# Hybrid layer of gated linear attention and differential attention with gated merge

A Trainium2 kernel in Tile, and a series of changes to it. Each change is traced through the code, then its result is given.

The kernel projects 256 tokens of width 2048, runs a gated linear attention branch and a differential attention branch, merges them through gates and writes a normalised output with a residual. Weights stream from HBM and are used in halves: `emit_half` splits each half into `hi_t` and `lo_t`, and `take` hands them in sequence to matmuls that accumulate in PSUM. A joint stage interleaves `block_products`, a seven-product block multiplication, with `others`; there `pinned[0]` keeps the matmuls in program order and `PHASE_AHEAD` lets emission run four halves ahead. Attention work such as `gla_scores` runs as generator tasks that `pump` advances between later halves, with their matmuls queued behind `latest[0]`. Tile generates the semaphores, and pools with fixed slot counts (`big`, `wpool`, `blocks`, later `more`) bound how far the engines run ahead.

## The inputs

The reference program's inputs, by name, type and shape:

~~~text
x: float32 [1, 256, 2048]
pre_norm_g: float32 [1, 2048]
post_norm_g: float32 [1, 2048]
w_in: float32 [1, 2048, 18448]
gla_gk_w2: float32 [1, 16, 1024]
gla_gk_b: float32 [1, 1024]
gla_norm_g: float32 [1, 512]
diff_lambda: float32 [1, 4, 64]
diff_norm_g: float32 [1, 128]
w_branch_a: float32 [1, 2048, 2048]
w_branch_b: float32 [1, 2048, 2048]
w_out: float32 [1, 2048, 2048]
~~~

## The kernel

This version passes the check below. Parts that the changes do not touch are left out, as marked.

~~~python
from contextlib import ExitStack
import concourse.bass as bass
from concourse import mybir
from concourse._compat import with_exitstack
F32 = mybir.dt.float32
F32R = mybir.dt.float32r
BF16 = mybir.dt.bfloat16
U8 = mybir.dt.uint8
AF = mybir.ActivationFunctionType
ALU = mybir.AluOpType
AX = mybir.AxisListType
P = 128
D = 2048
S = 256
KT = D // P
EPS = 1e-6
LAM_INIT = 0.2
LEVELS = (1, 2, 4, 8, 16, 32, 64)
VG = (416, 416, 416, 416, 400)
RANK = 16
AHEAD = 3
PHASE_AHEAD = 4
LANES = 3
X_LOADS = {0: (2, 2), 1: (4, 4), 2: (8, 4), 3: (12, 4)}
ROWS = {"two": 2, "tok": 4, "chan": KT}
WARM = 10
PRODUCTS = (1, 3, 2, 5, 6, 7, 4)
SETS = 10
MERGE = (0, 1, 6, 7)
GLA_GATES = (8, 9)
LEAD = 11
LINKS = {(3, 1): ("a", 0), (2, 0): ("a", 1), (7, 1): ("b", 0), (4, 0): ("b", 1)}
RAWS_AT = ((4, 1, 0), (2, 0, 1), (5, 1, 0))
PAIRS = [(g, pair) for g in range(4) for pair in range(2)]
EARLY = 2
PARTNERED = ((2, 1), (5, 1), (6, 0), (6, 1), (7, 0), (7, 1))
MORE_PARTNERS = ((0, 1, 0), (0, 1, 1), (0, 3, 1), (0, 5, 0))
LEAN = (1, 2, 3, 4, 6, 7, 8, 9)
SPILL_AT = (3, 0, 0)
PACE = {"linear": 1.75, "pairs": 1.75}
BIG = 18
MORE = 16
BRIDGE = 512
PUT_OFF = 6
LATE = (1, 5, 3, 6, 2, 7, 4)
LATE_COLS = ((0, 512), (1536, 1024))
LATE_ORDER = ".....p.p..pp.p.pp.p.p.pp.p.pp" ".pp.pp.p.pp.p.p.pp.p.pp"
BRANCH_COLS = (512, 0)
BRANCH_ORDER = ".p.p.p.p.pp.pp.pp.p.p.p..p"
HALF_SETS = ("ys0", "os0", "os1")
PARTS = ((0, 768, 0), (1024, 1664, 1), (1664, 2048, 0), (768, 1024, 1))
ENDS = ((0, 256, 0), (256, 768, 0), (1536, 2048, 0), (768, 1024, 0))
TURNED = (1024, 1536)
# ... lines 54 to 104 left out
def half_set_steps(name):
    steps = []
    for prod in LATE:
        r = {1: 0, 2: 2}.get(prod)
        steps += [("part", name, prod, h) if r is None else (name, r, h) for h in range(2)]
    return steps
def branch_steps():
    plain = [("y03", r, h) for r in (2, 3) for h in range(2)]
    plain += [(f"y1{g}", r, h) for g in range(2) for r in range(2) for h in range(2)]
    parts = half_set_steps("ys0")
    return [(plain, parts)[n == "p"].pop(0) for n in BRANCH_ORDER]
def late_steps():
    plain = [(f"y1{g}", r, h) for g in (2, 3) for r in range(4) for h in range(2)]
    plain += [(f"o{g}", r, h) for r in range(2) for g in range(2) for h in range(2)]
    parts = half_set_steps("os0") + half_set_steps("os1")
    return [(plain, parts)[n == "p"].pop(0) for n in LATE_ORDER]
@with_exitstack
def hybrid_kernel(ctx: ExitStack, tc, xt, xn, preg, postg, w, w2, gkb, glag, lamv, diffg, ident_d, causal_d, lmask_d, out):
    nc = tc.nc
    pe, act, dve, pool, sp = nc.tensor, nc.scalar, nc.vector, nc.gpsimd, nc.sync
    const = ctx.enter_context(tc.tile_pool(name="const", bufs=1))
    wpool = ctx.enter_context(tc.tile_pool(name="wpool", bufs=3))
    big = ctx.enter_context(tc.tile_pool(name="big", bufs=BIG))
    dram = ctx.enter_context(tc.tile_pool(name="dram", bufs=1, space=bass.MemoryType.DRAM))
    psum = ctx.enter_context(tc.tile_pool(name="psum", bufs=4, space=bass.MemoryType.PSUM))
    joint = ExitStack()
    blocks = joint.enter_context(tc.tile_pool(name="blocks", bufs=2))
    pools = [joint.enter_context(tc.tile_pool(name="first", bufs=2))]
    count = [0]
    def u(shape, name, dtype=F32):
        count[0] += 1
        return big.tile(shape, dtype, tag="u", name=f"{name}_{count[0]}")
    def u2(shape, name, dtype=F32):
        count[0] += 1
        return pools[1].tile(shape, dtype, tag="u2", name=f"{name}_{count[0]}")
    def sm(shape, name, dtype=F32, bufs=2):
        count[0] += 1
        return pools[0].tile(shape, dtype, tag=name, name=f"{name}_{count[0]}", bufs=bufs)
    def t2(shape, name):
        count[0] += 1
        return pools[0].tile(shape, F32, tag="t2", name=f"{name}_{count[0]}", bufs=4 if len(pools) == 1 else 12)
    def spill(t, name):
        count[0] += 1
        d = dram.tile(list(t.shape), t.dtype, name=f"{name}_{count[0]}")
        tc.keep_in_program_order(pool.dma_start(d, t))
        return d
    def fetch(d, name, make, queue=pool):
        t = make(list(d.shape), name, d.dtype)
        tc.keep_in_program_order(queue.dma_start(t, d))
        return t
    def ps(tag):
        count[0] += 1
        return psum.tile([P, 512], F32, tag=tag, name=f"{tag}_{count[0]}")
    def f32(ap):
        return ap.bitcast(F32)
# ... lines 160 to 166 left out
    def halves_of(*keys):
        return [(key, r, h) for key in keys for r in range(len(at[key])) for h in range(2)]
    def heads_order(pairs):
        return halves_of(*(f"{name}{g}{c}" for g, pair in pairs for name in ("dq", "dk") for c in (2 * pair, 2 * pair + 1)))
# ... lines 171 to 177 left out
    def weights(key, r):
        a, size = at[key][r]
        return w[a : a + P * size].rearrange("(p n) -> p n", p=P), size
    def block(s, i, t):
        return weights(f"set{s}", 2 * i + t)[0]
    def link(s, name, t):
        count[0] += 1
        c = blocks.tile([P, 2048], F32, tag="chain", name=f"{name}_{count[0]}", bufs=6)
        i = (pool if s else sp).dma_start(c, block(s, {"a": 0, "b": 3}[name], t))
        if s:
            tc.keep_in_program_order(i)
        chain[s, name, t] = c
# ... lines 190 to 206 left out
    def follow_set(s, prod, t, h):
        c = slice(1024 * h, 1024 * h + 1024)
        def accumulate(name, i):
            tc.keep_in_program_order(pool.dma_start(chain[s, name, i][:, c], block(s, 1, i)[:, c], accum_op=ALU.add))
# ... lines 211 to 213 left out
        if i is not None:
# ... lines 215 to 219 left out
            else:
                tc.keep_in_program_order(add)
    def part_link(s, name, make=u2):
        first, second = {"b": (3, None), "f": (3, 1), "e": (1, 0)}[name]
        for h in range(2):
# ... lines 225 to 250 left out
    def load(j):
# ... lines 252 to 255 left out
        if key == "v3" and r == 0:
            for i in range(2):
                link(0, "a", i)
        count[0] += 1
        alive[0] += 1
        raw = raws[key, r] = wpool.tile([P, 2048], F32, tag="raw", name=f"raw_{count[0]}")
# ... lines 262 to 277 left out
    loaded = [0]
    joint_loads = [False]
    joined_stage = [0]
    alive = [0]
    def load_next(done):
        j = max(loaded[0], done)
        while j < len(seq) and not (len(seq[j]) == 3 and seq[j][2] == 0):
            j += 1
        if j < len(seq) and alive[0] < 3:
            load(j)
            loaded[0] = j + 1
    def emit_half():
# ... lines 290 to 296 left out
        joined = e[0] == "set"
        for link_ in part_links.get(e, ()):
            part_link(*link_)
        if e[0] == "part":
            r = chain[e[1], {3: "b", 7: "f"}.get(e[2], "e"), e[3]]
        else:
            r = emit_set(*e[1:]) if joined else emit_plain(j, *e)
        n = r.shape[1]
        if e[0] in ("o2", "o3") and j + 1 < len(seq):
            make = u if e == ("o3", 1, 0) else u2
            hi_t, lo_t = make([P, 1024], "keep", F32R), make([P, 1024], "keep", F32R)
        elif joined_stage[0] and (j - joined_stage[0]) % 4 == 3:
            hi_t, lo_t = u([P, 1024], "hi", F32R), u([P, 1024], "lo", F32R)
        else:
            hi_t = wpool.tile([P, 1024], F32R, tag="hi", name=f"hi_{j}")
            lo_t = wpool.tile([P, 1024], F32R, tag="lo", name=f"lo_{j}")
        fine = 2 if j < 2 else 1
        cuts = [(n * i // fine, n * (i + 1) // fine) for i in range(fine)]
        if j == 0:
            prep_x(0)
            a, b = cuts[0]
            tc.keep_in_program_order(dve.tensor_copy(hi_t[:, a:b], r[:, a:b]))
            a, b = cuts[1]
            tc.keep_in_program_order(act.activation(hi_t[:, a:b], r[:, a:b], AF.Copy))
        for a, b in cuts:
            if j:
                act.activation(hi_t[:, a:b], r[:, a:b], AF.Copy)
            dve.tensor_tensor(out=lo_t[:, a:b], in0=r[:, a:b], in1=f32(hi_t[:, a:b]), op=ALU.subtract)
        if joined:
            follow_set(*e[1:])
        part_follow(e)
        ready[j] = (e, hi_t, lo_t)
    used = [0]
    def take(key):
        j = used[0]
        used[0] += 1
        while emitted[0] < min(j + 1 + (PHASE_AHEAD if joined_stage[0] else AHEAD), len(seq)):
            emit_half()
        e, hi, lo = ready.pop(j)
        assert key in (e, e[0]), (e, key)
        return hi, lo
    xs = [u([P, 2, 2, S], "xs", F32R) for _ in range(8)]
    preg_s = const.tile([P, KT], F32, name="preg_s")
    xraw = [u([P, 4, S], "xraw") for _ in range(4)]
    def load_x(kt, n, queue=sp):
        tc.keep_in_program_order(queue.dma_start(xraw[kt // 4][:, kt % 4 : kt % 4 + n, :], xt[:, kt : kt + n, :]))
# ... lines 343 to 345 left out
    def x_ops(kt):
        return xs[kt // 2][:, kt % 2, 0, :], xs[kt // 2][:, kt % 2, 1, :]
    def prep_x(kt):
# ... lines 349 to 352 left out
        for i in (
            act.activation(hi, src, AF.Copy, scale=g),
            dve.scalar_tensor_tensor(out=lo, in0=src, scalar=g, in1=f32(hi), op0=ALU.mult, op1=ALU.subtract),
        ):
# ... lines 357 to 359 left out
    def square_x(i):
        src = xraw[i // 2][:, 2 * (i % 2) : 2 * (i % 2) + 2, :].rearrange("p a t -> p (a t)")
        t = t2([P, 512], "xsq") if i else ssum
        tc.keep_in_program_order(act.activation(t, src, AF.Square))
        if i:
            dve.tensor_tensor(out=ssum, in0=ssum, in1=t, op=ALU.add)
    ident = const.tile([P, P], F32, name="ident")
    causal = const.tile([P, 3, P], F32, name="causal")
    lmask = const.tile([P, len(LEVELS) + 2, S], U8, name="lmask")
    gkb_s = const.tile([P, 8], F32, name="gkb_s")
    glag_s = const.tile([P, 4], F32, name="glag_s")
    diffg_s = const.tile([P, 1], F32, name="diffg_s")
    lam_s = sm([P, 4, 64], "lam_s", bufs=1)
    w2_tile = [blocks.tile([P, 8, P], F32, tag="s2h", name="w2_raw", bufs=1).rearrange("p a t -> p (a t)")]
# ... lines 374 to 389 left out
    ones = const.tile([P, P], F32, name="ones")
# ... lines 391 to 396 left out
    rstd = const.tile([P, 2], F32, name="rstd")
    half_rstd = const.tile([P, 2], F32, name="half_rstd")
    minus_half = const.tile([P, 2], F32, name="minus_half")
    minus_rstd = const.tile([P, 2], F32, name="minus_rstd")
    const.tile([P, 22], F32, name="margin")
    rstd_bc = const.tile([P, S], F32, name="rstd_bc")
    neg_lam = const.tile([P, 1], F32, name="neg_lam")
    neg_scale = const.tile([P, 2, 2], F32, name="neg_scale")
    score_scale = const.tile([P, 2], F32, name="score_scale")
    gla_eps = const.tile([P, 2], F32, name="gla_eps")
    neg_diffg = const.tile([P, 1], F32, name="neg_diffg")
    neg_half = const.tile([P, 8], F32, name="neg_half")
    pool.memset(neg_half, -0.5)
    def rsqrt(dst, src):
        pool.tensor_tensor(out=dst, in0=src, in1=neg_half[:, : src.free_size()], op=ALU.pow)
    def norm():
# ... lines 413 to 422 left out
        for m in range(2):
            dve.tensor_scalar(out=neg_scale[:, m], in0=rstd, scalar1=-0.125, scalar2=None, op0=ALU.mult)
        dve.tensor_scalar(out=half_rstd, in0=rstd, scalar1=0.5, scalar2=None, op0=ALU.mult)
        dve.tensor_scalar(out=minus_rstd, in0=rstd, scalar1=-1.0, scalar2=None, op0=ALU.mult)
        dve.tensor_scalar(out=minus_half, in0=rstd, scalar1=-0.5, scalar2=None, op0=ALU.mult)
# ... lines 428 to 445 left out
    def x_pair(kt):
        return xs[kt // 2][:, kt % 2].rearrange("p i t -> p (i t)")
    tasks = []
    ts, heads = {}, {}
    DONE = object()
    done = set()
    latest = [None]
    eager = set()
    def advance(some):
        with tc.issue_after(latest[0]):
            for task in some:
                r = next(task, DONE)
                (eager.add if r == "go" else eager.discard)(task)
                if r is DONE:
                    tasks.remove(task)
    def pump(n=1):
        advance(tasks[:n])
    def pump_eager():
        advance([task for task in tasks[:2] if task in eager])
    beat = [0.0]
    def tick(part):
        if pinned[0] or not ts:
            return
        beat[0] += part
        pace = PACE["pairs" if "out" in done else "linear"]
        if beat[0] > pace - 0.01:
            beat[0] -= pace
            pump(LANES)
    def product(out, pairs, first, last, **kw):
        for n, (lhs, rhs) in enumerate(pairs):
            i = pe.matmul(out, lhs, rhs, start=first and n == 0, stop=last and n == len(pairs) - 1, **kw)
        return i.ins
    def first_joint():
        n = VG[0]
        banks = [[ps(tag), ps(tag)] for tag in ("mm", "bg")]
        for kt in range(KT):
            hi, lo = take("v0")
            a = x_ops(kt)
            for w, parts in ((hi, (0, 1)), (lo, (0,))):
                for g in range(2):
# ... lines 486 to 495 left out
        return banks
    pinned = [False]
    def mm(*args, **kw):
        i = pe.matmul(*args, **kw)
        return tc.keep_in_program_order(i) if pinned[0] else i
    def half_tile(banks, n, q, ops, hi, lo, begin=0):
        for w, parts in ((hi, (0, 1)), (lo, (0,))):
            for j in range(2):
                kt = 2 * q + j
                a = ops(kt)
                for b in range(2):
                    for part in parts:
                        first, last = kt == begin and w is hi and part == 0, kt == KT - 1 and w is lo
                        i = mm(banks[b][:, :n], a[part][:, P * b : P * b + P], w[:, n * j : n * j + n], start=first, stop=last)
            latest[0] = i.ins
            tick(2 / 3 if w is hi else 1 / 3)
    def token_major(key, n, ops, step=1, upto=KT // 2):
        banks = [ps("mm"), ps("mm")]
        for q in range(upto):
            half_tile(banks, n, q, ops, *take(key))
            if not ts:
                pump(step)
        return banks
    def half_channel(o, h, hi, lo):
        turns = [(w, j) for w in (hi, lo) for j in range(8)]
        if h:
            turns.append(turns.pop(7))
        for n, (w, j) in enumerate(turns):
            kt, c = 8 * h + j, slice(P * j, P * j + P)
            if w is hi:
                i = mm(o, hi[:, c], x_pair(kt), start=kt == 0, stop=kt == KT - 1)
            else:
                i = mm(o[:, :S], lo[:, c], x_ops(kt)[0], start=False, stop=False)
            if n == 7:
                latest[0] = i.ins
                tick(2 / 3)
        latest[0] = i.ins
        tick(1 / 3)
    def channel_major(key):
        o = ps("mm")
        for h in range(2):
            half_channel(o, h, *take(key))
        return o[:, :S], o[:, S:]
    def gate(bank, b, dst):
        act.activation(dst, bank, AF.Silu, scale=rstd[:, b : b + 1])
    def split_out(bank, hi, lo, gain):
        act.activation(hi, bank, AF.Copy, scale=gain)
        dve.scalar_tensor_tensor(out=lo, in0=bank, scalar=gain, in1=f32(hi), op0=ALU.mult, op1=ALU.subtract)
    vh, vl = [None] * 4, [None] * 4
    vspill = [None] * 4
    lr = const.tile([P, 2, P], F32, name="lr")
    pool.memset(lr, 0.0)
    ones_r = const.tile([P, P], F32R, name="ones_r")
    def lend(tag, name, dtype=F32):
        count[0] += 1
        return blocks.tile([P, 8, P], dtype, tag=tag, name=f"{name}_{count[0]}", bufs=1).rearrange("p a t -> p (a t)")
    def forget_gate():
# ... lines 553 to 560 left out
        yield
        bank = ps("bg")
        for b in range(2):
            pe.transpose(bank[:, P * b : P * b + P], lr[:, b, :], ident)
        top = t2([P, 512], "lrh").bitcast(F32R)
        lrt = sm([P, S], "lrt", F32R, bufs=1)
        act.activation(top[:, :S], bank[:, :S], AF.Copy)
        for i in (0, 64):
            act.activation(lrt[i : i + 32, :], bank[i : i + 32, :S], AF.Copy)
            r = slice(i + 32, i + 64)
            dve.tensor_tensor(out=lrt[r, :], in0=bank[r, :S], in1=f32(top[r, :S]), op=ALU.subtract)
        yield
        gp.extend(u([P, 2, 4, P], "gp") for _ in range(2))
        for hf in range(2):
            for c in range(2):
                bank = ps("bg")
                for i in range(2):
                    ct = 4 * hf + 2 * c + i
                    o = bank[:, S * i : S * i + S]
                    pe.matmul(o, w2_s[:, P * ct : P * ct + P], lrt, start=True, stop=True)
                for i in range(2):
                    ct = 4 * hf + 2 * c + i
                    act.activation(gp[hf][:, :, 2 * c + i, :], bank[:, S * i : S * i + S].rearrange("p (b t) -> p b t", b=2), AF.Identity, bias=gkb_s[:, ct : ct + 1])
            yield
        e = [lend(tag, "e") for tag in ("r3h", "r3l")]
        z = [t.rearrange("p b c t -> p (b c t)") for t in gp]
        for hf in range(2):
            act.activation(e[hf], z[hf], AF.Abs)
            yield
            act.activation(e[hf], e[hf], AF.Exp, scale=-1.0)
            yield
        for hf in range(2):
            act.activation(e[hf], e[hf], AF.Ln, bias=1.0)
            yield
            dve.scalar_tensor_tensor(out=z[hf], in0=z[hf], scalar=0.0, in1=e[hf], op0=ALU.min, op1=ALU.subtract)
        gp[:] = [spill(t, "gp") for t in gp]
        done.add("gate")
    gp = []
    def evacuate(start, banks, n, lo):
        c0 = start
        while lo < n:
            h, c = c0 // 512, c0 % 512
            m = min(n - lo, 512 - c)
            if c == 0:
                vh[h], vl[h] = u([P, 2, 512], "vh", F32R), u([P, 2, 512], "vl", F32R)
            for b in range(2):
                src, r = banks[b][:, lo : lo + m], rstd[:, b : b + 1]
                hi = vh[h][:, b, c : c + m]
                act.activation(hi, src, AF.Copy, scale=r)
                dve.scalar_tensor_tensor(out=vl[h][:, b, c : c + m], in0=src, scalar=r, in1=f32(hi), op0=ALU.mult, op1=ALU.subtract)
            if c + m == 512:
                vspill[h] = spill(vh[h], "vh"), spill(vl[h], "vl")
            lo += m
            c0 += m
    def first_groups(banks):
        for g in range(2):
            evacuate(VG[0] * g - RANK * g, banks[g], VG[0], RANK * (1 - g))
            if g == 0:
                for b in range(2):
                    for i in range(4):
                        act.activation(lr[:, b, 32 * i : 32 * i + RANK], banks[0][b][:, :RANK], AF.Copy, scale=rstd[:, b : b + 1])
    sums = {}
    put_off = []
    def sum_operands():
        for kt in range(KT):
            x = xraw[kt // 4][:, kt % 4, :]
            act.activation(x, x, AF.Copy, scale=preg_s[:, kt : kt + 1])
            if kt % 4 == 3:
                yield
        temps = []
        for n in range(2):
            count[0] += 1
            temps.append(blocks.tile([P, 2, 8, P], F32, tag="chain", name=f"temp_{count[0]}", bufs=6))
        r1, s2, s4 = (temps[n // 2][:, n % 2] for n in range(3))
        def part(i, j, q):
            return xraw[2 * j + q][:, :, P * i : P * i + P]
        def rows(t, q):
            return t[:, 4 * q : 4 * q + 4]
        def split(name, t):
            hi, lo = (blocks.tile([P, 8, P], F32R, tag=f"{name}{e}", name=f"{name}{e}", bufs=1) for e in "hl")
            act.activation(hi, t, AF.Copy)
            dve.tensor_tensor(out=lo, in0=t, in1=f32(hi), op=ALU.subtract)
            sums[name] = hi, lo
        for q in range(2):
            dve.tensor_tensor(out=rows(r1, q), in0=part(1, 1, q), in1=part(1, 0, q), op=ALU.subtract)
            dve.scalar_tensor_tensor(out=rows(s2, q), in0=rows(r1, q), scalar=-1.0, in1=part(0, 0, q), op0=ALU.mult, op1=ALU.subtract)
        yield
        for q in range(2):
            dve.scalar_tensor_tensor(out=rows(s4, q), in0=rows(s2, q), scalar=-1.0, in1=part(0, 1, q), op0=ALU.mult, op1=ALU.subtract)
        split("s4", s4)
        yield
        split("r1", r1)
        yield
        split("s2", s2)
        def last_sum():
            r3 = temps[1][:, 1]
            for q in range(2):
                dve.tensor_tensor(out=rows(r3, q), in0=part(0, 0, q), in1=part(1, 0, q), op=ALU.subtract)
            split("r3", r3)
        put_off.append(last_sum)
    def late():
        norm_row()
        yield
        lam()
        yield
    tasks.append(load_constants())
    first_groups(first_joint())
    tasks.append(late())
    tasks.append(forget_gate())
    tasks.append(sum_operands())
    start = 2 * VG[0] - RANK
    for g in (2, 3):
        evacuate(start, token_major(f"v{g}", VG[g], x_ops, 2), VG[g], 0)
        start += VG[g]
    while tasks:
        pump()
    gspill = [None] * (2 * SETS)
    def head_part(t, o, o2, scaled):
        act.activation(t, o2, AF.Copy)
        dve.tensor_tensor(out=t, in0=o, in1=t, op=ALU.add)
        if scaled:
            dve.tensor_tensor(out=t, in0=t, in1=rstd_bc, op=ALU.mult)
    def split_spill(t):
        hi = t2([P, 2, S], "dh")
        act.activation(hi.bitcast(F32R), t, AF.Copy)
        dve.tensor_tensor(out=t, in0=t, in1=hi, op=ALU.subtract)
        return spill(hi, "dh"), spill(t, "dl")
    def others():
        banks = [ps("bg"), ps("bg")]
        for q in range(KT // 2):
# ... lines 691 to 695 left out
        for hf in range(2):
            for name in ("k", "q"):
                part = u([P, 2, 4, P], name)
                for c in range(4):
                    o = ps("bg")
                    for h in range(2):
                        half_channel(o, h, *take(f"{name}{hf}{c}"))
                        if h:
# ... lines 704 to 709 left out
                            if c == 3:
                                ts[name, hf] = spill(part, name)
                        yield
        for g, pair in PAIRS[:EARLY]:
# ... lines 714 to 724 left out
    def operand(prod, kt):
        if prod in (1, 2, 4):
            i, j = {1: (0, 0), 2: (0, 1), 4: (1, 1)}[prod]
            return [t[:, P * i : P * i + P] for t in x_ops(8 * j + kt)]
        return [t[:, kt, :] for t in sums[{3: "s4", 5: "r1", 6: "s2", 7: "r3"}[prod]]]
    owed = []
    def settle_owed():
        while owed:
            n, t, name = owed.pop(0)
            gspill[n] = spill(t, name)
    def block_products(s):
        x = ps("mm")
# ... lines 737 to 739 left out
        def right_done(b):
            dst = halves["r"][:, b, :]
            if s in MERGE:
                act.activation(dst, dst, AF.Tanh, scale=minus_half[:, b : b + 1])
            else:
                act.activation(dst, dst, AF.Silu, scale=minus_rstd[:, b : b + 1])
        def left_done(b, src):
            if s in MERGE:
                act.activation(halves["l"][:, b, :], src, AF.Tanh, scale=half_rstd[:, b : b + 1])
            elif s in GLA_GATES:
                gate(src, b, halves["l"][:, b, :])
            else:
                act.activation(halves["l"][:, b, :], src, AF.Copy, scale=rstd[:, b : b + 1])
        for prod in PRODUCTS:
            if prod not in bank:
# ... lines 755 to 798 left out
                            if s + 1 == SETS:
                                settle_owed()
                    yield
    sets = (step for s in range(SETS) for step in block_products(s))
    rest = others()
    pinned[0] = joint_loads[0] = True
    joined_stage[0] = emitted[0]
    fetched = []
    for n, step in enumerate(phase_steps()):
        if n == PUT_OFF:
            put_off.pop()()
        if step == ("set", SETS - 1, 7, 1, 0):
            for hf in range(2):
                fetched.append([fetch(ts[name, hf], name, u) for name in ("q", "k")])
                gp[hf] = fetch(gp[hf], "gp", u)
        next(sets if step[0] == "set" else rest)
    for gen in (sets, rest):
        assert next(gen, DONE) is DONE
    pinned[0] = joint_loads[0] = False
    joined_stage[0] = 0
    joint.close()
    more = ctx.enter_context(tc.tile_pool(name="more", bufs=MORE))
    pools[:] = ctx.enter_context(tc.tile_pool(name="small", bufs=2)), more
    att = [None, None]
    def view(t, off, *dims):
        base = t[:, 0:1] if len(t.shape) == 2 else t.rearrange("p a b c -> p (a b c)")[:, 0:1]
        return bass.AP(base.tensor, base.offset + off, [list(base.ap[0])] + [list(d) for d in dims])
    def gla_scores(hf):
        q, k = fetched[hf]
        if hf:
            yield
        pre = gp[hf]
        aall = u2([P, 3, 2, P], "att")
        a = aall[:, :2]
        ah, al = u2([P, 3, 2, P], "ath", F32R), u2([P, 3, 2, P], "atl", F32R)
        att[hf] = ah, al
        flat3 = "p a h t -> p (a h t)"
        es, eh, el = aall.rearrange(flat3), ah.rearrange(flat3), al.rearrange(flat3)
        pairs = "p (g i t) -> p g i t"
        def add_pairs(dst, src, n):
            dst = dst.rearrange("p (g t) -> p g t", t=n)
            src = src.rearrange(pairs, i=2, t=n)
            dve.tensor_tensor(out=dst, in0=src[:, :, 0, :], in1=src[:, :, 1, :], op=ALU.add)
        flat4 = "p b c t -> p (b c t)"
        own = u2([P, 2, 4, P], "own")
        dve.tensor_tensor(out=own, in0=q, in1=k, op=ALU.mult)
        add_pairs(es[:, :512], own.rearrange(flat4), P)
        decay = u2([P, 1024], "decay")
        act.activation(decay, pre.rearrange(flat4), AF.Exp, scale=1.0 / 16.0)
        yield
        dve.tensor_tensor(out=q, in0=q, in1=decay.rearrange("p (b c t) -> p b c t", b=2, c=4), op=ALU.mult)
        total = pre.rearrange(flat4)
        yield
        for n, m in enumerate(LEVELS):
# ... lines 853 to 867 left out
            if m < LEVELS[-1]:
# ... lines 869 to 872 left out
                dve.tensor_tensor(out=total[:, : 512 // m], in0=pairs_of[:, :, 0], in1=pairs_of[:, :, 1], op=ALU.add)
                act.activation(decay[:, : 512 // m], total[:, : 512 // m], AF.Exp, scale=1.0 / 16.0)
            else:
                last = ((2 * m, segs), (1, m))
# ... lines 877 to 880 left out
            if m == 1:
                yield
                full = ps("bg")
                for o, c in ((full, slice(0, 512)), (bank[:, :S], slice(512, 768))):
                    pe.matmul(o, ones_r, eh[:, c], start=True, stop=False)
                    pe.matmul(o, ones_r, el[:, c], start=False, stop=True)
                dve.copy_predicated(a.rearrange("p b h t -> p (b h t)"), lmask[:, 7:9, :].rearrange("p a t -> p (a t)"), full)
            else:
# ... lines 889 to 908 left out
    def gla_out():
        back = {}
        def bring(n):
            back[n] = [fetch(d, "vback", u) for d in vspill[n]]
        def weigh(n):
            hf, h = n // 2, n % 2
            if h == 0:
                for i in (2 * hf, 2 * hf + 1):
                    oah[i], oal[i] = u2([P, 2, 2, S], "oah", F32R), u2([P, 2, 2, S], "oal", F32R)
            (ah, al), (xh_, xl_) = att[hf], back.pop(n)
            banks = [ps("bg"), ps("bg")]
            trio = lambda i, b: ((ah[:, i, h, :], xh_[:, b, :]), (ah[:, i, h, :], xl_[:, b, :]), (al[:, i, h, :], xh_[:, b, :]))
            product(banks[0], trio(0, 0), True, True)
            product(banks[1], trio(2, 0), True, False)
            product(banks[1], trio(1, 1), False, True)
            ssq = sm([P, 2], "gssq")
            junk = sm([P, 512], "junk", BF16, bufs=1)
# ... lines 926 to 964 left out
    def place(t, d, m, h):
        tc.keep_in_program_order(sp.dma_start(f32(t[64 * h : 64 * h + 64, m]), d[64 * m : 64 * m + 64]))
    scoring = {}
    waiting = [(g, pair) for g in range(4) for pair in range(2)]
    def diff_lane(n):
# ... lines 970 to 980 left out
        def ask():
            if waiting:
                ahead.append(waiting.pop(0))
                missing.extend(("q", "kh", "kl"))
        def arrive():
            if not missing or (*ahead[0], "dk") not in heads:
# ... lines 987 to 1031 left out
        def turned(w):
            bank = ps("bg")
            for i in range(3):
                pe.transpose(bank[:, P * i : P * i + P], w["prob"][0][:, P * i : P * i + P], ident)
            w["wt"] = w["prob"][1]
            act.activation(w["wt"], bank[:, :384], AF.Copy)
# ... lines 1038 to 1058 left out
        def scaled(w):
            for b in range(2):
                act.activation(w["out"][:, b, :], w["out"][:, b, :], AF.Copy, scale=w["scale"][:, b : b + 1])
# ... lines 1062 to 1141 left out
        def split(name, t):
            hi, lo = (t2([P, 4, P], f"{name}{x}") for x in "hl")
            to[name] = hi.bitcast(F32R), lo.bitcast(F32R)
            act.activation(to[name][0], t, AF.Copy)
            dve.tensor_tensor(out=to[name][1], in0=t, in1=hi, op=ALU.subtract)
# ... lines 1147 to 1159 left out
    def diff_heads(g, pair):
        for name in ("dq", "dk"):
            t = t2([P, 2, S], name)
            for c in range(2):
                head_part(t[:, c, :], *channel_major(f"{name}{g}{2 * pair + c}"), name == "dk")
            heads[g, pair, name] = split_spill(t)
    def a_ops(kt):
        h, j = kt // 4, kt % 4
        i = 2 * (h // 2) + j // 2
        return oah[i][:, j % 2, h % 2, :], oal[i][:, j % 2, h % 2, :]
    def b_ops(kt):
        return obh[kt // 4][:, kt % 4, :], obl[kt // 4][:, kt % 4, :]
    m0 = gspill[12:16]
    for g, pair in PAIRS[EARLY:]:
        diff_heads(g, pair)
# ... lines 1175 to 1177 left out
    def first_merged(g, banks):
        for b in range(2):
            t = parts_a[g][:, b, :]
            with tc.high_priority(offset=100):
                dve.scalar_tensor_tensor(out=t, in0=t, scalar=1.0, in1=banks[b], op0=ALU.add, op1=ALU.mult)
    for g in range(4):
        parts_a.append(fetch(m0[g], "part", u))
        banks = token_major(f"y0{g}", 512, a_ops, LANES, 4 if g == 3 else 8)
        if g < 3:
            first_merged(g, banks)
    gb = []
    def settle(q):
        while not {("pair", q // 2, pair) for pair in range(2)} <= done:
            pump(LANES)
# ... lines 1192 to 1194 left out
    def turn(g):
        for _ in range({0: 3}.get(g, 2)):
            yield
        copies = u2([P, 4, S], "copy") if g < 2 else None
        if g < 2:
            turned_f32.append(copies)
        for i in range(2):
# ... lines 1202 to 1209 left out
            if g < 2:
                act.activation(copies[:, 2 * i : 2 * i + 2, :].rearrange("p a t -> p (a t)"), bank, AF.Copy, scale=0.5)
            yield
        done.add(("turn", g))
    late = {}
    def merged(g, banks):
# ... lines 1216 to 1222 left out
        tasks.append(turn(g))
    yc = []
    def ycell(b, g):
        return yc[b][:, 512 * g : 512 * g + 512]
    pg, xres, yg = [], [], {}
    def m_ops(kt):
        return mh[kt // 4][:, kt % 4, :], ml[kt // 4][:, kt % 4, :]
    def cell(b, g):
        if (b, g // 2) not in yg:
            yg[b, g // 2] = u([P, 1024], "yg")
        return yg[b, g // 2][:, 512 * (g % 2) : 512 * (g % 2) + 512]
    ssq = sm([P, 2, 5], "ossq", bufs=1)
    def left(g):
        return any(512 * g == cols[0] for cols in LATE_COLS)
    def square(b, bank, n, i):
        junk = sm([P, 512], "junk", BF16, bufs=1)
        act.activation(junk[:, :n], bank, AF.Square, accum_out=ssq[:, b, i : i + 1])
# ... lines 1240 to 1246 left out
    def gain(b, src, lo, n):
        c = slice(lo % 1024, lo % 1024 + n)
        return dve.tensor_tensor(out=yg[b, lo // 1024][:, c], in0=src, in1=pg[lo // 1024][:, c], op=ALU.mult)
    def subtotal(b, parts):
        r = sm([P, 1], "or", bufs=2)
        dve.tensor_reduce(out=r, in_=ssq[:, b, :parts], op=ALU.add, axis=AX.X)
        dve.tensor_scalar(out=r, in0=r, scalar1=1.0 / D, scalar2=EPS, op0=ALU.mult, op1=ALU.add)
        return r
    def root(b, bank, n, r):
        junk = sm([P, 512], "junk", BF16, bufs=1)
        last = sm([P, 1], "olast", bufs=2)
        act.activation(junk[:, :n], bank, AF.Square, accum_out=last)
        tc.keep_in_program_order(dve.scalar_tensor_tensor(out=r, in0=last, scalar=1.0 / D, in1=r, op0=ALU.mult, op1=ALU.add))
        rsqrt(r, r)
    def send(b, r, parts):
        for lo, up, queue in parts:
            c = slice(lo % 1024, lo % 1024 + up - lo)
            t, x = yg[b, lo // 1024][:, c], xres[b][lo // 1024][:, c]
            tc.keep_in_program_order(dve.scalar_tensor_tensor(out=t, in0=t, scalar=r, in1=x, op0=ALU.mult, op1=ALU.add))
            (sp, act)[queue].dma_start(out[P * b : P * b + P, lo:up], t)
    def half_operand(ops, to, prod, kt):
        if prod in (1, 2, 4):
            i, j = {1: (0, 0), 2: (0, 1), 4: (1, 1)}[prod]
            return [t[:, P * i : P * i + P] for t in ops(4 * j + kt)]
        name = {3: "s4", 5: "r1", 6: "s2", 7: "r3"}[prod]
        while name not in to:
            pump(LANES)
        return [t[:, kt, :] for t in to[name]]
    held = {}
    def half_set(s, ops, to, place, cols):
        x, y, z = ps("bg"), None, None
        left_g, right_g = (c // 512 for c in cols)
        kept = {}
        for prod in LATE:
            if prod == 5:
                y = ps("bg")
            if prod == 2:
                z = ps("bg")
            out = {5: y, 3: y, 2: z}.get(prod, x)
            for h in range(2):
                r = {1: 0, 2: 2}.get(prod)
                hi, lo = take(("part", s, prod, h) if r is None else (s, r, h))
                for w, parts in ((hi, (0, 1)), (lo, (0,))):
                    for j in range(2):
                        kt = 2 * h + j
                        a = half_operand(ops, to, prod, kt)
                        for part in parts:
                            first = prod in (1, 5, 2) and kt == 0 and w is hi and part == 0
                            last = kt == 3 and w is lo
                            i = mm(out, a[part], w[:, 512 * j : 512 * j + 512], start=first, stop=last, skip_group_check=True)
                latest[0] = i.ins
                if h:
                    if prod in (1, 5, 3):
                        kept[prod] = t2([P, 512], f"p{prod}")
                        act.activation(kept[prod], out, AF.Copy)
                    if prod == 6:
                        with tc.high_priority(offset=100):
                            dve.tensor_tensor(out=place(0, right_g), in0=x, in1=kept[3], op=ALU.add)
                    if prod == 2:
                        dve.tensor_tensor(out=place(0, left_g), in0=z, in1=kept[1], op=ALU.add)
                    if prod == 7:
                        with tc.high_priority(offset=100):
                            dve.tensor_tensor(out=place(1, right_g), in0=x, in1=kept[5], op=ALU.add)
                    if prod == 4:
                        if s != "os1":
                            act.activation(place(1, left_g), x, AF.Copy)
                        else:
                            held["x"] = x
                            act.activation(cell(1, left_g)[:, :256], x[:, :256], AF.Copy)
                yield
    def late_plain():
        for g in (2, 3):
            banks = [ps("mm"), ps("mm")]
            for q in range(8):
                half_tile(banks, 512, q, b_ops, *take(f"y1{g}"))
                if g == 2 and q == 3:
                    for i in (2, 3):
                        gb.append(fetch(gspill[i], "gateb", u))
                if put_off and q == 0:
                    put_off.pop()()
# ... lines 1327 to 1330 left out
                yield
        pg.extend(u([P, 1024], "pg") for _ in range(2))
        for i in range(2):
            sp.dma_start(pg[i], postg[1024 * i : 1024 * i + 1024].partition_broadcast(P))
# ... lines 1335 to 1343 left out
    def branch_plain(banks):
        for q in range(4, 8):
            half_tile(banks, 512, q, a_ops, *take("y03"))
            yield
        first_merged(3, banks)
        for g in range(2):
            banks = [ps("mm"), ps("mm")]
            for q in range(4, 8):
                settle(q)
                half_tile(banks, 512, q, b_ops, *take(f"y1{g}"), begin=8)
                if g == 0 and q == 5:
                    for i in range(2):
                        gb.append(fetch(gspill[i], "gateb", u))
                whole.append(banks) if q == 7 else None
                yield
    whole = []
    yc.extend(u([P, 1024], "yc") for _ in range(2))
    parts, plain = half_set("ys0", b_ops, ob_sums, ycell, BRANCH_COLS), branch_plain(banks)
    pinned[0] = True
    for n, step in enumerate(branch_steps()):
        next(parts if step[0] in ("part", "ys0") else plain)
        if step == ("part", "ys0", 7, 1):
            merged(0, whole[0])
        if n % 3 == 2 or {"lane0", "lane1"} <= done:
            pump(LANES if len(tasks) > 1 else 1)
    pinned[0] = False
    for gen in (parts, plain):
        assert next(gen, DONE) is DONE
    merged(1, whole[1])
    def late_sums():
        while not {("turn", 0), ("turn", 1)} <= done:
            yield
        yield from half_sums(turned_f32, late)
# ... lines 1377 to 1380 left out
    for step in late_steps():
        if step[0] in ("part", *HALF_SETS):
            next(parts)
        else:
            next(plain)
            pump(1 if ("turn", 1) in done else 2)
    pinned[0] = False
    for gen in (parts, plain):
        assert next(gen, DONE) is DONE
# ... lines 1390 to 1420 left out
    for c in range(2):
# ... lines 1422 to 1433 left out
        else:
            end = ps("bg")
            c = slice(TURNED[0] % 1024, TURNED[0] % 1024 + 512)
            t = yg[1, 1][:, c]
            pe.matmul(end, ident, xres[1][1][:, c], start=True, stop=False)
            root(1, bank, 256, r1)
            tc.keep_in_program_order(gain(1, bank, 1792, 256))
            diag = t2([P, 512], "diag")[:, :P]
            tc.keep_in_program_order(act.activation(diag, ident, AF.Copy, scale=r1))
            pe.matmul(end, diag, t, start=False, stop=True)
            done_ = t2([P, 512], "done")
            tc.keep_in_program_order(act.activation(done_, end, AF.Copy))
            act.dma_start(out[P:, TURNED[0] : TURNED[1]], done_)
            send(1, r1, ENDS)
def kernel(**inputs):
# ... lines 1449 to 1458 left out
    for _, kind, src, cols in chunk_plan():
        m = np.concatenate([mats[src][:, c : c + n] for c, n in cols], axis=1)
        t = m.reshape(KT, P, m.shape[1]).transpose(1, 0, 2)
        for r, rows, c, n in tiles_of(m.shape[1], kind):
            pieces.append(np.ascontiguousarray(t[:, r : r + rows, c : c + n]).reshape(-1))
    w = np.concatenate(pieces)
# ... lines 1465 to 1468 left out
    for n, m in enumerate(LEVELS):
        for b in range(2):
            for c, t in enumerate(t for t in range(P) if (t // m) % 2 == 1 - b):
                ok = i // m == t // m + (1 if b else -1)
                for h in range(2):
                    lmask[:, n, 128 * b + 64 * h + c] = ok
    eye = np.eye(P, dtype=f)
    for r in range(2):
        lmask[:, len(LEVELS) + r] = np.concatenate([eye, eye], axis=1)
    arrays = {
# ... lines 1479 to 1487 left out
        "diffg": np.ascontiguousarray(a["diff_norm_g"][0].reshape(P, 1)),
        "ident": np.eye(P, dtype=f),
        "causal": causal,
        "lmask": lmask,
    }
    nc = bacc.Bacc("TRN2", target_bir_lowering=False, num_devices=1, dynamic_dma_scratch_size=4096)
    args = [nc.dram_tensor(f"in_{n}_dram", v.shape, mybir.dt.from_np(v.dtype), kind="ExternalInput").ap() for n, v in arrays.items()]
    args.append(nc.dram_tensor("out_0_dram", (S, D), F32, kind="ExternalOutput").ap())
# ... lines 1496 to 1500 left out
~~~

## The check

Each version is built for the chip and then run in the instruction-level simulator with its race detector on. The run must end, and the outputs must be finite and agree with the reference within bounds. A version can fail by a data race (a PSUM bank conflict among them), a semaphore race, a deadlock, NaN or inf, wrong values, a read of memory that it has not written, or a refusal by the build. The simulator fills memory that was never written with NaN and refuses most reads of bytes that still belong to an earlier tile. Tile gives a tile its slot at its first write; tiles of one tag take their slots in the order in which the code first writes them, while other ready work may be reordered; a deadlock over slots is found when the kernel is built.

## Change 1, to the kernel above

~~~diff
--- before.py
+++ after.py
@@ -38,7 +38,8 @@
 LEAN = (1, 2, 3, 4, 6, 7, 8, 9)
 SPILL_AT = (3, 0, 0)
 PACE = {"linear": 1.75, "pairs": 1.75}
-BIG = 18
+BIG = 16
+SPARE = 2
 MORE = 16
 BRIDGE = 512
 PUT_OFF = 6
@@ -125,6 +126,7 @@
     const = ctx.enter_context(tc.tile_pool(name="const", bufs=1))
     wpool = ctx.enter_context(tc.tile_pool(name="wpool", bufs=3))
     big = ctx.enter_context(tc.tile_pool(name="big", bufs=BIG))
+    spare = ctx.enter_context(tc.tile_pool(name="spare", bufs=SPARE))
     dram = ctx.enter_context(tc.tile_pool(name="dram", bufs=1, space=bass.MemoryType.DRAM))
     psum = ctx.enter_context(tc.tile_pool(name="psum", bufs=4, space=bass.MemoryType.PSUM))
     joint = ExitStack()
@@ -134,6 +136,9 @@
     def u(shape, name, dtype=F32):
         count[0] += 1
         return big.tile(shape, dtype, tag="u", name=f"{name}_{count[0]}")
+    def u3(shape, name, dtype=F32):
+        count[0] += 1
+        return spare.tile(shape, dtype, tag="u3", name=f"{name}_{count[0]}")
     def u2(shape, name, dtype=F32):
         count[0] += 1
         return pools[1].tile(shape, dtype, tag="u2", name=f"{name}_{count[0]}")
@@ -306,7 +311,7 @@
             make = u if e == ("o3", 1, 0) else u2
             hi_t, lo_t = make([P, 1024], "keep", F32R), make([P, 1024], "keep", F32R)
         elif joined_stage[0] and (j - joined_stage[0]) % 4 == 3:
-            hi_t, lo_t = u([P, 1024], "hi", F32R), u([P, 1024], "lo", F32R)
+            hi_t, lo_t = u3([P, 1024], "hi", F32R), u3([P, 1024], "lo", F32R)
         else:
             hi_t = wpool.tile([P, 1024], F32R, tag="hi", name=f"hi_{j}")
             lo_t = wpool.tile([P, 1024], F32R, tag="lo", name=f"lo_{j}")
@@ -570,7 +575,7 @@
             r = slice(i + 32, i + 64)
             dve.tensor_tensor(out=lrt[r, :], in0=bank[r, :S], in1=f32(top[r, :S]), op=ALU.subtract)
         yield
-        gp.extend(u([P, 2, 4, P], "gp") for _ in range(2))
+        gp.extend(u3([P, 2, 4, P], "gp") for _ in range(2))
         for hf in range(2):
             for c in range(2):
                 bank = ps("bg")
@@ -810,7 +815,7 @@
         if step == ("set", SETS - 1, 7, 1, 0):
             for hf in range(2):
                 fetched.append([fetch(ts[name, hf], name, u) for name in ("q", "k")])
-                gp[hf] = fetch(gp[hf], "gp", u)
+                gp[hf] = fetch(gp[hf], "gp", u3)
         next(sets if step[0] == "set" else rest)
     for gen in (sets, rest):
         assert next(gen, DONE) is DONE
@@ -1357,7 +1362,7 @@
                 whole.append(banks) if q == 7 else None
                 yield
     whole = []
-    yc.extend(u([P, 1024], "yc") for _ in range(2))
+    yc.extend(u3([P, 1024], "yc") for _ in range(2))
     parts, plain = half_set("ys0", b_ops, ob_sums, ycell, BRANCH_COLS), branch_plain(banks)
     pinned[0] = True
     for n, step in enumerate(branch_steps()):
~~~

The change cuts `big` to 16 slots and adds a two-slot pool `spare`, from which `u3` serves every fourth `hi_t`, `lo_t` pair of the joint stage, both uses of `gp`, and `yc`. Two things are to be checked: whether 16 slots of `big` cover the tiles still made by `u`, and whether every `hi_t` and `lo_t` made after the `gp` fetches gets a `u3` slot before `gla_scores` must run.

At the step `("set", SETS - 1, 7, 1, 0)` the kernel above draws four q and k tiles and two `gp` tiles from the 18 slots of `big`, beside one `hi_t`, `lo_t` pair already emitted and not yet taken and the `xs` tiles that product 4 still reads. Here only the four q and k tiles are drawn from it, so `big` has two slots fewer and carries four tiles fewer. That step is not short of `u` slots.

`spare` has two slots, and the two `fetch(gp[hf], "gp", u3)` calls fill both. `gla_scores` reads them through `pre` and, at the first of `LEVELS` only, through `total`, and its `u2` tiles come from `more`, opened after the loop. Six set takes remain from this step: two halves of product 7 and four of product 4. Each emits the half four ahead, and every fourth `j` asks `u3`.

When the loop ends, one of the four halves emitted ahead is such a pair, and the first `dq` of `diff_heads` needs it. An earlier such pair, emitted inside the loop for product 4 after the `gp` fetches, stands before it in the order of `u3`, and the `hi_t` of that earlier pair finds 2 of 2 slots held. `gla_scores` is pumped between later halves, and its `u2` tiles come from `more`, opened after the loop. The half waits for `gp`, and `gp` waits for work behind the half: a deadlock.

Verdict: it deadlocks.

Result: the version deadlocked.

~~~text
DeadlockException: Deadlock detected!
Tile hi_516_5509 (needed by I-5511, InstActivation from kernel.py::328) is waiting for a slot of tag 'u3' of pool 'spare' (bufs=2); all of that tag's slots are held by gp_511_5489, gp_514_5495.
Tile raw_550_5727 (needed by I-5728, InstDMACopy from kernel.py::269) is waiting for a slot of tag 'raw' of pool 'wpool' (bufs=3); all of that tag's slots are held by raw_521_5561, raw_524_5583, raw_539_5665.
Tile hi_373_5667 (needed by I-5669, InstActivation from kernel.py::328) is waiting for a slot of tag 'hi' of pool 'wpool' (bufs=3); all of that tag's slots are held by hi_367_5521, hi_371_5585, hi_372_5634.
If the tiles on a line above must be live at the same time, raise bufs= for their tag or give some of them another tag.
  line 1501, in kernel: with tile.TileContext(nc) as tc:
~~~

## Change 2, to the kernel above

~~~diff
--- before.py
+++ after.py
@@ -38,7 +38,8 @@
 LEAN = (1, 2, 3, 4, 6, 7, 8, 9)
 SPILL_AT = (3, 0, 0)
 PACE = {"linear": 1.75, "pairs": 1.75}
-BIG = 18
+BIG = 16
+SPARE = 2
 MORE = 16
 BRIDGE = 512
 PUT_OFF = 6
@@ -125,6 +126,7 @@
     const = ctx.enter_context(tc.tile_pool(name="const", bufs=1))
     wpool = ctx.enter_context(tc.tile_pool(name="wpool", bufs=3))
     big = ctx.enter_context(tc.tile_pool(name="big", bufs=BIG))
+    spare = ctx.enter_context(tc.tile_pool(name="spare", bufs=SPARE))
     dram = ctx.enter_context(tc.tile_pool(name="dram", bufs=1, space=bass.MemoryType.DRAM))
     psum = ctx.enter_context(tc.tile_pool(name="psum", bufs=4, space=bass.MemoryType.PSUM))
     joint = ExitStack()
@@ -134,6 +136,9 @@
     def u(shape, name, dtype=F32):
         count[0] += 1
         return big.tile(shape, dtype, tag="u", name=f"{name}_{count[0]}")
+    def u3(shape, name, dtype=F32):
+        count[0] += 1
+        return spare.tile(shape, dtype, tag="u3", name=f"{name}_{count[0]}")
     def u2(shape, name, dtype=F32):
         count[0] += 1
         return pools[1].tile(shape, dtype, tag="u2", name=f"{name}_{count[0]}")
@@ -306,7 +311,7 @@
             make = u if e == ("o3", 1, 0) else u2
             hi_t, lo_t = make([P, 1024], "keep", F32R), make([P, 1024], "keep", F32R)
         elif joined_stage[0] and (j - joined_stage[0]) % 4 == 3:
-            hi_t, lo_t = u([P, 1024], "hi", F32R), u([P, 1024], "lo", F32R)
+            hi_t, lo_t = u3([P, 1024], "hi", F32R), u3([P, 1024], "lo", F32R)
         else:
             hi_t = wpool.tile([P, 1024], F32R, tag="hi", name=f"hi_{j}")
             lo_t = wpool.tile([P, 1024], F32R, tag="lo", name=f"lo_{j}")
@@ -570,7 +575,7 @@
             r = slice(i + 32, i + 64)
             dve.tensor_tensor(out=lrt[r, :], in0=bank[r, :S], in1=f32(top[r, :S]), op=ALU.subtract)
         yield
-        gp.extend(u([P, 2, 4, P], "gp") for _ in range(2))
+        gp.extend(u3([P, 2, 4, P], "gp") for _ in range(2))
         for hf in range(2):
             for c in range(2):
                 bank = ps("bg")
@@ -810,10 +815,12 @@
         if step == ("set", SETS - 1, 7, 1, 0):
             for hf in range(2):
                 fetched.append([fetch(ts[name, hf], name, u) for name in ("q", "k")])
-                gp[hf] = fetch(gp[hf], "gp", u)
+                gp[hf] = fetch(gp[hf], "gp", u3)
         next(sets if step[0] == "set" else rest)
     for gen in (sets, rest):
         assert next(gen, DONE) is DONE
+    gp[:] = [fetch(t, "gp", u3) for t in gp]
+    fetched.append([fetch(ts[name, 1], name, u) for name in ("q", "k")])
     pinned[0] = joint_loads[0] = False
     joined_stage[0] = 0
     joint.close()
@@ -1357,7 +1364,7 @@
                 whole.append(banks) if q == 7 else None
                 yield
     whole = []
-    yc.extend(u([P, 1024], "yc") for _ in range(2))
+    yc.extend(u3([P, 1024], "yc") for _ in range(2))
     parts, plain = half_set("ys0", b_ops, ob_sums, ycell, BRANCH_COLS), branch_plain(banks)
     pinned[0] = True
     for n, step in enumerate(branch_steps()):
~~~

The change moves `gp`, `yc` and every fourth `hi_t`, `lo_t` pair of the joint stage to a two-slot pool `spare`, cuts `big` to 16, and fetches `gp` and one q/k pair again after the joint loop. Two things are to be checked: whether the second `gp` fetch gets `u3` slots while its source tiles are live, and whether 16 slots of `big` hold the extra q/k pair.

Inside the loop the two `fetch(gp[hf], "gp", u3)` calls take both slots of `spare`. After the loop, `gp[:] = [fetch(t, "gp", u3) for t in gp]` reads those tiles and replaces the list before `gla_scores` looks at it, so this copy is what releases them. Each copy needs a `u3` slot for its target while 2 of 2 are held by the sources. That is a circle by itself.

An earlier request meets the full pool first. From the loop's fetch on, six set takes remain: two halves of product 7 and four of product 4. Each emits one half, as does the one take of `others` among them, and these seven successive `j` include two with `% 4 == 3`; already the first one's `hi_t` asks `u3`. In the tag's order it stands before the second `gp` tiles. So `hi_t` waits for a `gp` slot, the `gp` slots wait for the copies, and the copies' targets wait behind `hi_t`.

The extra q/k pair is not reached: `fetch` keeps DMAs on `pool` in program order, so it stands behind the blocked `gp` copy, and `big` is not tested by it. The build deadlocks over `u3`.

Verdict: it deadlocks.

Result: the version deadlocked.

~~~text
DeadlockException: Deadlock detected!
Tile hi_516_5509 (needed by I-5511, InstActivation from kernel.py::328) is waiting for a slot of tag 'u3' of pool 'spare' (bufs=2); all of that tag's slots are held by gp_511_5489, gp_514_5495.
Tile raw_554_5735 (needed by I-5736, InstDMACopy from kernel.py::269) is waiting for a slot of tag 'raw' of pool 'wpool' (bufs=3); all of that tag's slots are held by raw_521_5561, raw_524_5583, raw_543_5673.
Tile hi_373_5675 (needed by I-5677, InstActivation from kernel.py::328) is waiting for a slot of tag 'hi' of pool 'wpool' (bufs=3); all of that tag's slots are held by hi_367_5521, hi_371_5585, hi_372_5642.
If the tiles on a line above must be live at the same time, raise bufs= for their tag or give some of them another tag.
  line 1503, in kernel: with tile.TileContext(nc) as tc:
~~~

## Change 3, to the kernel above

This one passes the check and is taken as given; later changes start from it.

~~~diff
--- before.py
+++ after.py
@@ -38,7 +38,8 @@
 LEAN = (1, 2, 3, 4, 6, 7, 8, 9)
 SPILL_AT = (3, 0, 0)
 PACE = {"linear": 1.75, "pairs": 1.75}
-BIG = 18
+BIG = 16
+SPARE = 2
 MORE = 16
 BRIDGE = 512
 PUT_OFF = 6
@@ -125,6 +126,7 @@
     const = ctx.enter_context(tc.tile_pool(name="const", bufs=1))
     wpool = ctx.enter_context(tc.tile_pool(name="wpool", bufs=3))
     big = ctx.enter_context(tc.tile_pool(name="big", bufs=BIG))
+    spare = ctx.enter_context(tc.tile_pool(name="spare", bufs=SPARE))
     dram = ctx.enter_context(tc.tile_pool(name="dram", bufs=1, space=bass.MemoryType.DRAM))
     psum = ctx.enter_context(tc.tile_pool(name="psum", bufs=4, space=bass.MemoryType.PSUM))
     joint = ExitStack()
@@ -134,6 +136,9 @@
     def u(shape, name, dtype=F32):
         count[0] += 1
         return big.tile(shape, dtype, tag="u", name=f"{name}_{count[0]}")
+    def u3(shape, name, dtype=F32):
+        count[0] += 1
+        return spare.tile(shape, dtype, tag="u3", name=f"{name}_{count[0]}")
     def u2(shape, name, dtype=F32):
         count[0] += 1
         return pools[1].tile(shape, dtype, tag="u2", name=f"{name}_{count[0]}")
@@ -306,7 +311,7 @@
             make = u if e == ("o3", 1, 0) else u2
             hi_t, lo_t = make([P, 1024], "keep", F32R), make([P, 1024], "keep", F32R)
         elif joined_stage[0] and (j - joined_stage[0]) % 4 == 3:
-            hi_t, lo_t = u([P, 1024], "hi", F32R), u([P, 1024], "lo", F32R)
+            hi_t, lo_t = u3([P, 1024], "hi", F32R), u3([P, 1024], "lo", F32R)
         else:
             hi_t = wpool.tile([P, 1024], F32R, tag="hi", name=f"hi_{j}")
             lo_t = wpool.tile([P, 1024], F32R, tag="lo", name=f"lo_{j}")
@@ -570,7 +575,7 @@
             r = slice(i + 32, i + 64)
             dve.tensor_tensor(out=lrt[r, :], in0=bank[r, :S], in1=f32(top[r, :S]), op=ALU.subtract)
         yield
-        gp.extend(u([P, 2, 4, P], "gp") for _ in range(2))
+        gp.extend(u3([P, 2, 4, P], "gp") for _ in range(2))
         for hf in range(2):
             for c in range(2):
                 bank = ps("bg")
~~~

## Change 4, on top of change 3

~~~diff
--- before.py
+++ after.py
@@ -813,12 +813,12 @@
         if n == PUT_OFF:
             put_off.pop()()
         if step == ("set", SETS - 1, 7, 1, 0):
-            for hf in range(2):
-                fetched.append([fetch(ts[name, hf], name, u) for name in ("q", "k")])
-                gp[hf] = fetch(gp[hf], "gp", u)
+            fetched.append([fetch(ts[name, 0], name, u) for name in ("q", "k")])
         next(sets if step[0] == "set" else rest)
     for gen in (sets, rest):
         assert next(gen, DONE) is DONE
+    gp[:] = [fetch(t, "gp", u3) for t in gp]
+    fetched.append([fetch(ts[name, 1], name, u) for name in ("q", "k")])
     pinned[0] = joint_loads[0] = False
     joined_stage[0] = 0
     joint.close()
~~~

The change leaves only the first q/k fetch inside the joint loop and moves the second q/k fetch and both `gp` fetches, now into `u3`, after it. Two things are to be checked: whether the last `hi_t` and `lo_t` have released both `u3` slots when the `gp` fetches need them, and whether `big` has slots for both q/k pairs at their new places until `gla_scores` reads them.

Every take in the loop emits the half four ahead, so at its end four halves are emitted and not yet taken. Four successive `j` contain exactly one with `% 4 == 3`: one `hi_t`, `lo_t` pair, before `gp` in the order of `u3`. The next takes are those of `diff_heads` for `PAIRS[2]`, whose first `dq` makes two `channel_major` calls of two halves each. These four halves were loaded and split by code before the `gp` fetches, and the head's first `spill` follows both channels. No DMA queued on `pool` behind the fetch is needed, so the matmuls free both slots and `gp` gets them. Nothing asks `u3` behind `gp`: after the loop `joined_stage[0]` is 0, and `yc` comes from `u` here.

The version it starts from puts six fetched tiles into `big` at the loop's step and keeps them for `gla_scores`. Here two enter at that step and two after the loop, so from its end `big` carries four in place of six. `others` is exhausted by then, so `ts[name, 1]` is spilled; its pair becomes `fetched[1]`, and `gp[hf]` is an SBUF tile when `gla_scores` reads it.

Verdict: it passes the check.

Result: the version passed the check.
